# A change to a kernel

A Trainium2 kernel in raw Bass. Each change is traced through the code before it is run; then its result is given, and at the end why.

## The inputs

From the reference program:

~~~python
D_MODEL = 1024
BATCH = 1
SEQ = 256
DEPTH = 2
DEC_BATCH = 1
DEC_SEQ = 512
PAST_LEN = 128
N_MIXERS = 2
D_FF = 2816
FFN_RESIDUAL_WEIGHT = 0.5
CONV_WIDTH = 31
CONV_HALF = CONV_WIDTH // 2
N_HEADS = 8
QK_NOPE_DIM = 128
QK_ROPE_DIM = 64
V_HEAD_DIM = 128
Q_LORA_RANK = 384
KV_LORA_RANK = 256
ROPE_THETA = 10000.0
Q_BLOCK = 128
NORM_EPS = 1e-6
kernel_name = 'hybrid_conformer_mla_encoder'
_drawn_inputs = setup_inputs
def setup_inputs(seed: int = 0) -> dict:
    key = jax.random.key(seed)
    ks = iter(jax.random.split(key, 64))
    def w(shape, fan_in):
        return jax.random.normal(next(ks), shape, jnp.float32) * fan_in ** -0.5
    def g(n):
        return 1.0 + 0.01 * jax.random.normal(next(ks), (n,), jnp.float32)
    def b(n):
        return 0.01 * jax.random.normal(next(ks), (n,), jnp.float32)
    p = {}
    p['x_prompt'] = jax.random.normal(next(ks), (BATCH, SEQ, D_MODEL), jnp.float32)
    p['x_sample'] = jax.random.normal(next(ks), (DEC_BATCH, DEC_SEQ, D_MODEL), jnp.float32)
    def add_ffn(prefix):
        p[prefix + '_pre_g'] = g(D_MODEL)
        p[prefix + '_w_gate'] = w((D_MODEL, D_FF), D_MODEL)
        p[prefix + '_w_up'] = w((D_MODEL, D_FF), D_MODEL)
        p[prefix + '_w_down'] = w((D_FF, D_MODEL), D_FF)
        p[prefix + '_post_g'] = g(D_MODEL)
    add_ffn('l0_ffn1')
    p['l0_mix_pre_g'] = g(D_MODEL)
    p['l0_conv_w_pw1'] = w((D_MODEL, 2 * D_MODEL), D_MODEL)
    p['l0_conv_b_pw1'] = b(2 * D_MODEL)
    p['l0_conv_w_dw'] = w((CONV_WIDTH, D_MODEL), CONV_WIDTH)
    p['l0_conv_b_dw'] = b(D_MODEL)
    p['l0_conv_ln_g'] = g(D_MODEL)
    p['l0_conv_ln_b'] = b(D_MODEL)
    p['l0_conv_w_pw2'] = w((D_MODEL, D_MODEL), D_MODEL)
    p['l0_conv_b_pw2'] = b(D_MODEL)
    p['l0_mix_post_g'] = g(D_MODEL)
    add_ffn('l0_ffn2')
    add_ffn('l1_ffn1')
    p['l1_mix_pre_g'] = g(D_MODEL)
    p['l1_mla_w_dq'] = w((D_MODEL, Q_LORA_RANK), D_MODEL)
    p['l1_mla_q_norm_g'] = g(Q_LORA_RANK)
    p['l1_mla_w_uq'] = w((Q_LORA_RANK, N_HEADS * (QK_NOPE_DIM + QK_ROPE_DIM)), Q_LORA_RANK)
    p['l1_mla_w_dkv'] = w((D_MODEL, KV_LORA_RANK + QK_ROPE_DIM), D_MODEL)
    p['l1_mla_kv_norm_g'] = g(KV_LORA_RANK)
    p['l1_mla_w_uk'] = w((KV_LORA_RANK, N_HEADS * QK_NOPE_DIM), KV_LORA_RANK)
    p['l1_mla_w_uv'] = w((KV_LORA_RANK, N_HEADS * V_HEAD_DIM), KV_LORA_RANK)
    p['l1_mla_w_o'] = w((N_HEADS * V_HEAD_DIM, D_MODEL), N_HEADS * V_HEAD_DIM)
    p['l1_mix_post_g'] = g(D_MODEL)
    add_ffn('l1_ffn2')
    return p
def setup_inputs(seed=0):
    import zlib
    import numpy as np
    out = dict(_drawn_inputs(seed))
    spreads = {}
    factors = {'l0_ffn1_pre_g': 7.749,
     'l0_ffn1_post_g': 8.0,
     'l0_mix_pre_g': 7.321,
     'l0_conv_b_pw1': 4.33,
     'l0_conv_ln_g': 5.233,
     'l0_conv_ln_b': 4.063,
     'l0_mix_post_g': 7.168,
     'l0_ffn2_pre_g': 8.0,
     'l0_ffn2_post_g': 8.0,
     'l1_ffn1_pre_g': 8.0,
     'l1_ffn1_post_g': 8.0,
     'l1_mix_pre_g': 8.0,
     'l1_mla_q_norm_g': 8.0,
     'l1_mla_kv_norm_g': 8.0,
     'l1_mix_post_g': 64.0,
     'l1_ffn2_pre_g': 64.0,
     'l1_ffn2_post_g': 64.0,
     'l0_conv_b_dw': 4.219,
     'l0_conv_b_pw2': 3.575}
    for name, (base, spread) in spreads.items():
        noise = np.random.default_rng([zlib.crc32(name.encode()), seed]).standard_normal(out[name].shape)
        drawn = base * np.exp(spread * noise) if base else spread * noise
        out[name] = __import__('jax').numpy.asarray(drawn.astype(out[name].dtype))
    for name, factor in factors.items():
        out[name] = (out[name] * factor).astype(out[name].dtype)
    return out
~~~

## The kernel

This version passes the check below. Parts that the changes do not touch are left out, as marked.

~~~python
from contextlib import ExitStack
import concourse.bass as bass
from concourse import mybir
F32 = mybir.dt.float32
F32R = mybir.dt.float32r
I32 = mybir.dt.int32
ALU = mybir.AluOpType
ACT = mybir.ActivationFunctionType
AX_X = mybir.AxisListType.X
P = 128
D_MODEL = 1024
KT = D_MODEL // P
D_FF = 2816
PROMPT, SAMPLE = 256, 512
TOK = PROMPT + SAMPLE
TILES = TOK // P
HALF = TOK // 2
WIDE = 512
EPS = 1e-6
SUBS = ("ffn", "conv", "ffn", "ffn", "mla", "ffn")
CHUNKS = D_FF // P
FFN_BLOCKS = ((0, 4), (4, 2), (6, 4), (10, 4), (14, 4), (18, 4))
PLAIN = 4
FFNS = [b for b, kind in enumerate(SUBS) if kind == "ffn"]
ROW_BLOCKS = ((0, 4), (4, 4))
TAPS = 31
PE_TAPS = (0, 4, 4, 4, 5, 6, 8, 11)
POOL_TAPS = (9, 9, 9, 9, 8, 8, 8, 10)
DVE_TAPS = [TAPS - p - g for p, g in zip(PE_TAPS, POOL_TAPS)]
CHAINED = [sum(DVE_TAPS[:c]) for c in range(9)]
PRODUCTS = [sum(POOL_TAPS[:c]) for c in range(9)]
POOLED = [sum(g - 1 for g in POOL_TAPS[:c]) for c in range(9)]
PAD = TAPS // 2
SEG = PROMPT + 2 * PAD
PADDED = SEG + SAMPLE + 2 * PAD
CONV_OUT = PADDED - 2 * PAD
PART = CONV_OUT // 2
CIN_SLOTS = 4
HEADS = 8
NOPE, ROPE, VDIM = 128, 64, 128
Q_RANK, KV_RANK = 384, 256
QT, KVT = Q_RANK // P, KV_RANK // P
LAT = QT + KVT + 1
KV_COLS = KV_RANK + ROPE
PAIRS = HEADS // 2
# ... lines 46 to 51 stand in the diff
PROJ_NO = {item: n for n, item in enumerate(PROJ)}
SEED = float(0x5F3759DF - (1 << 31))
ROOT_GAIN = 1024.0 / 27.0
def square_scale(count, factor=1.0):
    return ROOT_GAIN / factor / float(count) ** 0.5
def root_eps(factor=1.0):
    return EPS * (ROOT_GAIN / factor) ** 2
def factor(b):
    return 0.5 if SUBS[b] == "ffn" else 1.0
RING = 8
MLA_SLOTS = (0, 1, 2, 3, 4, 5, 6, 7, 0, 1, 2, 3, 0, 1, 2, 3, 0, 1, 2, 4, 5, 6, 7)
DQ, LATENT_W = 0, 4
QN_UNIT, KV_UNIT = (3, 9, 11, 13), (8, 10, 12, 14)
UNIT0, SLOT, LOADED, UNIT, SUM_NO = [], [], [], {}, {}
def place_units():
    for b, kind in enumerate(SUBS):
        UNIT0.append(len(SLOT))
        free, turn = [list(range(4)), list(range(4, 8))], 0
        def group(names, loaded=4, after=(0, 1, 2, 3)):
            slots = free[turn % 2]
            for i, name in enumerate(names):
                UNIT[name] = len(SLOT)
                SLOT.append(slots[i])
                LOADED.append(i < loaded)
            free[turn % 2] = [slots[i] for i in after]
            return turn + 1
        if kind == "mla":
            SLOT.extend(MLA_SLOTS)
            LOADED.extend([True] * len(MLA_SLOTS))
        elif kind == "conv":
            for i in range(0, 3 * KT, 4):
                turn = group([("conv", i + k) for k in range(4)])
        else:
            for c0, n in FFN_BLOCKS:
                for c in range(c0, c0 + n, 2):
                    if c < PLAIN:
                        turn = group([("column", b, c + k, g) for k in range(2) for g in range(2)])
                    else:
                        for g in range(2):
                            SUM_NO[len(SLOT)] = len(SUM_NO)
                            turn = group([("pair", b, c, g, k) for k in range(4)], 2, (0, 2, 3, 1))
                turn = group([("row", b, c, h) for h in range(2) for c in range(c0, c0 + n, 2)], 4,
                             (0, 1, 2, 3) if n == 4 else (2, 3, 0, 1))
place_units()
UNITS = len(SLOT)
LOADS = [sum(SLOT[i] == SLOT[u] and LOADED[i] for i in range(u + 1)) for u in range(UNITS)]
WHERE = [sum(LOADED[:u]) for u in range(UNITS)]
TASKS = []
for _u in range(UNITS):
    TASKS += ([("sums", _u)] if _u in SUM_NO else []) + [("split", _u)]
def blocks(b):
    return FFN_BLOCKS if SUBS[b] == "ffn" else ROW_BLOCKS
def column_unit(b, c):
    return UNIT0[b] + 2 * c if SUBS[b] == "conv" else UNIT["column", b, c, 0]
def row_unit(b, c, h=0):
    if SUBS[b] == "ffn":
        return UNIT["row", b, c // 2 * 2, h]
    return UNIT0[b] + (2 * KT if SUBS[b] == "conv" else 15) + c
VEC = {}
_col = 0
for _name, _n in (("b_pw1", 2 * KT), ("b_dw", KT), ("ln_g", KT), ("ln_b", KT), ("w_dw", KT * TAPS)):
    VEC[_name] = _col
    _col += _n
VECS = _col
PRE_ROW, POST_ROW, PW2_ROW, Q_ROW, KV_ROW, ROWS = 0, 6, 12, 13, 14, 15
PRODUCTS7 = (("A11", "B11"), ("S2", "T2"), ("A12", "B21"), ("S3", "T3"), ("S1", "T1"), ("A22", "T4"), ("S4", "B22"))
PAIR_UNIT = {"B11": (0, 0), "B21": (0, 1), "T3": (1, 0), "B22": (1, 1), "T1": (2, 0), "T2": (2, 1), "T4": (3, 0)}
PAIR_BANKS = ((0, 1, 2), (3, 6, 7))
PAIR_OUT = ((2, 2, 0, 1), (4, 5, 1, 0), (5, 6, 0, 0), (6, 7, 1, 1))
SUM_STEPS = [(1, "h"), (1, "l"), (1, "s"), (3, "h"), (3, "l"), (3, "s"), (1, "p"), (2, "h"),
# ... lines 122 to 131 left out
Q_KEYS = [(0, PROMPT) if t < 2 else (PROMPT, SAMPLE) for t in range(TILES)]
# ... lines 133 to 471 left out
def trunk(nc, x_in, weights, vectors, rows, rope_in, ident_in, y_out, x_kept):
    work = plan()
    with ExitStack() as ctx:
# ... lines 475 to 487 left out
        xn = sbuf("xn", [P, 2, KT, TOK], F32R)
# ... lines 489 to 503 left out
        soft = sbuf("soft", [P, 4, 3])
# ... lines 505 to 507 left out
        sums = {1: over("sum1", [P, 2, 4, HALF], spare, F32R), 2: over("sum2", [P, 2, 4, HALF], spot["x"], F32R),
                3: over("sum3", [P, 2, 4, HALF], spot["x"] + block_bytes, F32R), 4: xn[:, :, 0:4, 0:HALF]}
        raw_sums = {i: over(f"raw_sum{i}", [P, 2, 4, HALF], at) for i, at in (
            (1, spare), (2, spot["x"]), (3, spot["x"] + block_bytes))}
        raw_sums[4] = over("raw_sum4", [P, 2, KT, TOK], spot["xn"])[:, :, 0:4, 0:HALF]
# ... lines 513 to 516 left out
        y_gained = over("y_gained", [P, D_MODEL], spot["xn"])
# ... lines 518 to 530 left out
        val2 = over("val", [P, 2, 2, TILES, VDIM], spot["w_stage"] + 4 * D_MODEL * 4, F32R)
        probs_end = spare + 3 * SAMPLE * 4 + 2 * KEYS * 2 * P * 4
        val = [[val2[:, 0, i] for i in range(2)], [val2[:, 1, i] for i in range(2)],
# ... lines 534 to 536 left out
        probs = over("probs", [P, 3, SAMPLE], spare)
# ... lines 538 to 543 left out
        ps = ctx.enter_context(nc.psum_tensor("ps", [P, 8, WIDE], F32))
# ... lines 545 to 568 left out
        rq_full, rq_done, rq_turn_full, qr_hi, qr_done = (
            sem(n) for n in ("rq_full", "rq_done", "rq_turn_full", "qr_hi", "qr_done"))
        proj_full, proj_hi, proj_done = sem("proj_full"), sem("proj_hi"), sem("proj_done")
        s_full, s_max, s_nmax, s_exp, s_inv, p_done = (
            sem(n) for n in ("s_full", "s_max", "s_nmax", "s_exp", "s_inv", "p_done"))
        pt_full, pt_hi, pt_done = sem("pt_full"), sem("pt_hi"), sem("pt_done")
        pv_full, o_hi, o_done, stored = sem("pv_full"), sem("o_hi"), sem("o_done"), sem("stored")
        def cols(half):
            return slice(half * HALF, (half + 1) * HALF)
        def toks(t):
            return slice(t * P, (t + 1) * P)
        def half_row(h):
            return slice(h * WIDE, (h + 1) * WIDE)
# ... lines 582 to 588 left out
        def input_block(name, i, k):
            if name[0] == "S":
                return sums[int(name[1])][:, i, k, :]
            return xn[:, i, 4 * (int(name[2]) - 1) + k, cols(2 - int(name[1]))]
        def sum_parts(b, i, part):
            def block(n, j):
                return (sums[n][:, j] if isinstance(n, int) else
                        xn[:, j, 4 * (int(n[1]) - 1):4 * int(n[1]), cols(2 - int(n[0]))]).bitcast(F32)
# ... lines 597 to 628 left out
        def qr(h, i, rows_, cols_):
            return xn[rows_, i, h + 1, cols_] if h + 1 < HEADS else qr7[i][rows_, cols_]
        def own_rows(h):
            return slice(h % 2 * ROPE, (h % 2 + 1) * ROPE)
        def rope_places(t):
            def places(i):
                even = [(xn[0:ROPE, i, 1:8:2, toks(t)], (0, 4))]
                odd = [(xn[ROPE:P, i, 2:7:2, toks(t)], (0, 3)), (qr7[i][ROPE:P, toks(t)].rearrange(
# ... lines 637 to 641 left out
        def proj_places(no):
# ... lines 643 to 648 left out
            return [([val[(2 * at + e) % 3][j][:, 2 * i:2 * i + 2, :] for j in range(2)], heads[:, :, e, :])
# ... lines 650 to 716 left out
        def _(pool):
            done = [0, 0]
            for kind, *at in work.steps:
# ... lines 720 to 723 left out
                if kind == "rope_q" and at[0] < 4:
# ... lines 725 to 727 left out
                    for h in (2 * at[0], 2 * at[0] + 1):
                        other = own_rows(h + 1)
                        for i in range(2):
# ... lines 731 to 733 left out
                            pool.memset(qr(h, i, other, slice(0, TOK)).bitcast(F32), 0.0).then_inc(blanks, 1)
# ... lines 735 to 781 left out
                elif kind == "back":
                    t, = at
                    for i in range(2):
                        k = slice(4 * i, 4 * i + 4)
                        pool.wait_ge(ln_hi, 2 * t + i + 1)
                        pool.tensor_tensor(xn[:, 1, k, toks(t)], zs[:, t % 2, k, :], xn[:, 0, k, toks(t)].bitcast(F32),
                                           ALU.subtract).then_inc(ln_done, 1)
        @block.tensor
        def _(pe):
            def mm3(out, a, m, start, stop):
                pe.matmul(out, a[0], m[0], start=start, stop=False)
                pe.matmul(out, a[0], m[1], start=False, stop=False)
                return pe.matmul(out, a[1], m[0], start=False, stop=stop)
# ... lines 795 to 800 left out
            def up(b, c, half, part, q):
# ... lines 802 to 810 left out
                for k in range(4 * part, 4 * part + 4):
                    for g in range(2):
                        mm = mm3(ps[:, bank + g, 0:HALF], unit(u + g, k * P, P), both(xn, k, cols(half)),
                                 k == 0, k == KT - 1)
                if part == 1:
                    mm.then_inc(up_full, 1)
            def winograd(b, c, g, i, m):
# ... lines 818 to 830 left out
                for k in range(4):
                    mm = mm3(ps[:, PAIR_BANKS[g][i % 3], 0:HALF], unit(u + unit_, column * WIDE + k * P, P),
                             [input_block(a, j, k) for j in range(2)], k == 0, k == 3)
                mm.then_inc(pair_full, 1)
            def down(b, n, t, h, j, d):
# ... lines 836 to 846 left out
                else:
                    pe.wait_ge(o_done, 3 * (c0 + nc_ - 1) + t // 2 + 1)
# ... lines 849 to 857 left out
                for k in range(nc_):
# ... lines 859 to 865 left out
                    else:
                        src, w = both(xn, c0 + k, toks(t)), unit(row_unit(b, c0 + k), h * WIDE, WIDE)
                    mm = mm3(ps[:, out_bank(last, j), :], src, w, k == 0, k == nc_ - 1)
                mm.then_inc(out_full, 1)
            def turn(b, t):
                no = norm_no(b, t)
                pe.wait_ge(xn_ready, no + 1)
                for i in range(2):
# ... lines 874 to 879 left out
                    for k in range(4):
                        mm = pe.transpose(ps[:, turn_bank(t) + i, k * P:(k + 1) * P],
                                          y[:, t, (4 * i + k) * P:(4 * i + k + 1) * P], ident[:, :])
                    mm.then_inc(turn_full, 1)
            def taps(c):
# ... lines 885 to 891 left out
                for i in range(PE_TAPS[c]):
                    at = tap_in(c, TAPS - PE_TAPS[c] + i)
                    for a in range(2):
                        mm = pe.matmul(taps_sum(c)[:, a, :], tap_w[:, c % 2, i, :], at[:, a * PART:(a + 1) * PART],
                                       start=i == 0, stop=i == PE_TAPS[c] - 1)
                mm.then_inc(taps_full, 1)
            def stats(t):
# ... lines 899 to 902 left out
                for k in range(KT):
                    mm = pe.transpose(ps[:, base + k // 4, k % 4 * P:(k % 4 + 1) * P], co[:, k, toks(t)], ident[:, :])
                mm.then_inc(ln_full, 1)
            def back(t):
                base = LN_BANKS[t % 3]
                for i in range(2):
                    pe.wait_ge(ln_xh, 2 * t + i + 1)
                    for k in range(4 * i, 4 * i + 4):
                        mm = pe.transpose(ps[:, base + i, k % 4 * P:(k % 4 + 1) * P],
                                          xh[:, t % 2, k * P:(k + 1) * P], ident[:, :])
                    mm.then_inc(ln_back, 1)
            def latent(which, t, i):
                pe.wait_ge(turn_done, 2 * norm_no(4, t + 1))
                pe.wait_ge(w_split, UNIT0[4] + (3 if which == "q" else 7))
                if i < 4:
                    pe.wait_ge(y_done, work.out_end[3] - 5 + i)
                else:
                    pe.wait_ge(lat_done, i - 3)
                n = Q_RANK if which == "q" else KV_COLS
                for k in range(KT):
                    w = flat(0, 3, k * n, n) if which == "q" else flat(4, 8, k * n, n)
                    mm = mm3(ps[:, i % 4, 0:n], both(xn, k, toks(t)), w, k == 0, k == KT - 1)
                mm.then_inc(lat_full, 1)
            def lat_turn(which, t):
                pe.wait_ge(lat_done, work.lat[which, t] + 1)
                if t == 0:
                    pe.wait_ge(turn_done, 2 * norm_no(4, 5))
                else:
                    last = {3: ("q", 5), 4: ("kv", 2), 5: ("kv", 3)}.get(t, (which, t - 1)) if which == "kv" else (which, t - 1)
                    pe.wait_ge(lat_turned, work.lat_turn[last] + 1)
                bank, c0 = lat_bank(which, t), 0 if which == "q" else Q_RANK
                for k in range(3):
                    src = key_tok[t] if c0 + k * P == Q_RANK + KV_RANK else lat_tok[:, t, c0 + k * P:c0 + (k + 1) * P]
                    mm = pe.transpose(ps[:, bank, k * P:(k + 1) * P], src, ident[:, :])
                mm.then_inc(lat_turn_full, 1)
            def rope_q(t):
                pe.wait_ge(lat_turned, work.lat_turn["q", t] + 1)
                pe.wait_ge(w_split, UNIT0[4] + 8)
                if t < 2:
                    pe.wait_ge(lat_done, 9 + t)
                else:
                    pe.wait_ge(rq_done, t - 1)
                for k in range(QT):
                    mm = mm3(ps[:, t % 2, :], both(lat, k, toks(t)), flat(4, 8, KT * KV_COLS + k * WIDE, WIDE),
                             k == 0, k == QT - 1)
                mm.then_inc(rq_full, 1)
            def rope_turn(t):
                pe.wait_ge(rq_done, t + 1)
                if t >= 2:
                    pe.wait_ge(qr_done, t - 1)
                for p in range(PAIRS):
                    mm = pe.transpose(ps[:, 6 + t % 2, p * P:(p + 1) * P], act_out[:, t % 2, p * P:(p + 1) * P],
                                      ident[:, :])
                mm.then_inc(rq_turn_full, 1)
            def proj(no):
                what, at, i = PROJ[no]
                bank, p, e = 2 + no % 2, at if what == "v" else at // 2, at % 2 * P
                if no < 2:
                    pe.wait_ge(lat_done, 11 + no)
                    pe.wait_ge(lat_turned, work.lat_turn["q", 3 * no + 2] + 1)
                else:
                    pe.wait_ge(proj_done, no - 1)
                    pe.wait_ge(lat_turned, 2 * TILES)
                u = UNIT0[4] + (QN_UNIT if what == "q" else KV_UNIT)[p]
                pe.wait_ge(w_split, u + 1)
                if what == "q":
                    for k in range(QT):
                        mm = mm3(ps[:, bank, 0:HALF], unit(u, k * 2 * P + e, P), both(lat, k, cols(i)),
                                 k == 0, k == QT - 1)
                elif what == "k":
                    for k in range(KVT):
                        mm = mm3(ps[:, bank, 0:HALF], unit(u, k * 4 * P + e, P), both(lat, QT + k, cols(i)),
                                 k == 0, k == KVT - 1)
                else:
                    for t in (2 * i, 2 * i + 1):
                        for k in range(KVT):
                            mm = mm3(ps[:, bank, t % 2 * 2 * P:(t % 2 + 1) * 2 * P], both(lat, QT + k, toks(t)),
                                     unit(u, k * 4 * P + 2 * P, 2 * P), k == 0, k == KVT - 1)
                mm.then_inc(proj_full, 1)
            def score(n):
                h, t = n // 6, n % 6
                k0, nk = Q_KEYS[t]
# ... lines 985 to 996 stand in the diff
                    False, True).then_inc(s_full, 1)
            def probs_turn(n):
                nk = Q_KEYS[n % 6][1]
                pe.wait_ge(p_done, n + 1)
                if n >= 2:
                    pe.wait_ge(pt_done, n - 1)
                for k in range(nk // P):
                    mm = pe.transpose(ps[:, 4 + n % 2, k * P:(k + 1) * P], probs[:, n % 3, k * P:(k + 1) * P],
                                      ident[:, :])
                mm.then_inc(pt_full, 1)
            def value(j):
                h = j // 3
                k0, nk = Q_KEYS[2 * (j % 3)]
# ... lines 1010 to 1019 stand in the diff
            for kind, *at in work.steps:
                if kind == "up":
                    up(*at)
                elif kind == "pair":
                    winograd(*at)
                elif kind == "down":
                    down(*at)
                elif kind == "turn":
                    turn(*at)
                elif kind == "taps":
                    taps(*at)
                elif kind == "stats":
                    stats(*at)
                elif kind == "back":
                    back(*at)
                elif kind == "latent":
                    latent(*at)
                elif kind == "lat_turn":
                    lat_turn(*at)
                elif kind == "rope_q":
                    rope_q(*at)
                elif kind == "rope_turn":
                    rope_turn(*at)
                elif kind == "proj":
                    proj(*at)
                elif kind == "score":
                    score(*at)
                elif kind == "probs_turn":
                    probs_turn(*at)
                elif kind == "value":
                    value(*at)
        @block.scalar
        def _(act):
            def split(u):
                s, n, first = SLOT[u], unit_columns(u), sum_group(u)
                if first is None or u == first:
                    act.wait_ge(w_loaded[s], 16 * LOADS[u])
                else:
                    act.wait_ge(w_sum, 4 * SUM_NO[first] + (0, 3, 2, 4)[u - first])
                act.activation(w_hi[:, s, 0:n], w_stage[:, s, 0:n], ACT.Copy).then_inc(w_rounded, 1)
            def up(b, c, half, part, q):
                if part == 0:
                    return
                bank = 2 * (q % 2)
                act.wait_ge(up_full, q + 1)
                if SUBS[b] == "conv":
                    if q - work.up_start[b] >= 2:
                        act.wait_ge(up_done, q - 1)
                    act.activation(act_out[:, q % 2, 0:HALF], ps[:, bank + 1, 0:HALF], ACT.Sigmoid,
                                   bias=v("b_pw1", KT + c)).then_inc(act_done, 1)
                else:
                    act.activation(act_out[:, q % 2, 0:HALF], ps[:, bank, 0:HALF], ACT.Silu).then_inc(act_done, 1)
            def take(b, c, half, q):
                c0 = max(s for s, _ in FFN_BLOCKS if s <= c)
                act.wait_ge(prod_done, ffn_no(b, q) + 1)
                act.activation(hid[:, 0, c - c0, cols(half)], ps[:, 2 * (q % 2) + 1, 0:HALF], ACT.Copy
                               ).then_inc(h_hi, 1)
            def winograd(b, c, g, i, m):
                no = m // 2
                if i == 0:
                    act.wait_ge(pair_full, 7 * m + 1)
                    if m > 0:
                        act.wait_ge(pair_sum, 7 * m)
                    act.activation(first_p[:, :], ps[:, PAIR_BANKS[g][0], 0:HALF], ACT.Copy).then_inc(pair_first, 1)
                elif i in (2, 4, 5, 6):
                    o = (2, 4, 5, 6).index(i)
                    _, n, chunk, half = PAIR_OUT[o]
                    if g == 0:
                        act.wait_ge(pair_sum, 7 * m + n)
                        act.activation(gates[o], gates[o], ACT.Silu).then_inc(gate_done, 1)
                    else:
                        act.wait_ge(pair_prod, 4 * no + o + 1)
                        act.activation(hid[:, 0, hid_chunk(c) + chunk, cols(half)], ps[:, PAIR_BANKS[1][i % 3], 0:HALF],
                                       ACT.Copy).then_inc(pair_hi, 1)
            def block_sum(b, n):
                i, part = SUM_STEPS[n]
                if part == "s":
                    act.wait_ge(sum_step, 16 * FFNS.index(b) + n + 1)
                    act.activation(sums[i][:, 0], raw_sums[i][:, 1], ACT.Copy).then_inc(sum_hi, 1)
# ... lines 1099 to 1118 left out
                    act.wait_ge(*squares[0])
                squared(act.activation(junk[:, :], x[:, t, :], ACT.Square, scale=square_scale(D_MODEL),
                                       accum_out=stat[:, 1, t, 0:1]), x_sq, norm_no(b, t) + 1)
            def enter(t):
                act.wait_ge(x_loaded[t], 16)
                square_x(0, t)
            def pre(b, t):
                if b > 0:
                    x_square(b, t)
            def x_square(b, t):
                act.wait_ge(x_done, norm_no(b - 1, t) + 1)
                square_x(b, t)
            def turn(b, t):
                for i in range(2):
                    act.wait_ge(turn_full, 2 * norm_no(b, t) + i + 1)
                    act.activation(xn[:, 0, 4 * i:4 * i + 4, toks(t)], ps[:, turn_bank(t) + i, :].rearrange(
                        "p (a n) -> p a n", a=4), ACT.Copy).then_inc(turn_hi, 1)
            def tap_weights(c):
                if c >= 3:
                    act.wait_ge(taps_full, c - 2)
                for i in range(PE_TAPS[c]):
                    ins = act.activation(tap_w[:, c % 2, i, :], ident[:, :], ACT.Copy,
                                         scale=v("w_dw", c * TAPS + TAPS - PE_TAPS[c] + i))
                ins.then_inc(tap_w_ready, 1)
            def product(c, k):
                n = PRODUCTS[c] + k
                act.wait_ge(up_done, work.q[1, c, 1] + 1)
                act.wait_ge(*squares[0])
                if n >= 3:
                    c_ = max(i for i in range(KT) if PRODUCTS[i] <= n - 3)
                    act.wait_ge(pool_added, POOLED[c_] + max(n - 3 - PRODUCTS[c_], 1))
                act.activation(tap_out[n % 3], tap_in(c, DVE_TAPS[c] + k), ACT.Copy,
                               scale=v("w_dw", c * TAPS + DVE_TAPS[c] + k)).then_inc(product_done, 1)
            def back(t):
                base = LN_BANKS[t % 3]
                for i in range(2):
                    act.wait_ge(ln_back, 2 * t + i + 1)
                    if t >= 2:
                        act.wait_ge(ln_done, 2 * (t - 1))
                    for k in range(4 * i, 4 * i + 4):
                        ins = act.activation(zs[:, t % 2, k, :], ps[:, base + i, k % 4 * P:(k % 4 + 1) * P],
                                             ACT.Silu, bias=v("ln_b", k), scale=v("ln_g", k))
                    ins.then_inc(ln_act, 1)
                    act.wait_ge(ln_act, 2 * t + i + 1)
                    act.activation(xn[:, 0, 4 * i:4 * i + 4, toks(t)], zs[:, t % 2, 4 * i:4 * i + 4, :], ACT.Copy
                                   ).then_inc(ln_hi, 1)
            def latent(which, t, i):
                n = Q_RANK if which == "q" else KV_RANK
                act.wait_ge(lat_full, i + 1)
                act.wait_ge(*squares[0])
                squared(act.activation(junk[:, 0:n], ps[:, i % 4, 0:n], ACT.Square, scale=square_scale(n),
                                       accum_out=stat[:, int(which == "kv"), t, 0:1]), lat_sq, i + 1)
            def lat_turn(which, t):
                k0, bank = 0 if which == "q" else QT, lat_bank(which, t)
                act.wait_ge(lat_turn_full, work.lat_turn[which, t] + 1)
                act.activation(lat[:, 0, k0:k0 + 3, toks(t)], ps[:, bank, 0:3 * P].rearrange(
                    "p (a n) -> p a n", a=3), ACT.Copy).then_inc(lat_hi, 1)
            def rope_turn(t):
                act.wait_ge(rq_turn_full, t + 1)
                for e, (hi, _) in enumerate(rope_places(t)):
                    for to, (p0, n) in hi:
                        ins = act.activation(to, turned_pairs(t, e, p0, n), ACT.Copy)
                ins.then_inc(qr_hi, 1)
            def proj(no):
                act.wait_ge(proj_full, no + 1)
                for (hi, _), src in proj_places(no):
                    ins = act.activation(hi, src, ACT.Copy)
                ins.then_inc(proj_hi, 1)
            def score(n):
                nk = Q_KEYS[n % 6][1]
# ... lines 1189 to 1195 stand in the diff
                act.wait_ge(pt_full, n + 1)
                if j >= 2:
                    act.wait_ge(pv_full, j - 1)
                act.activation(pt[j % 2][0][:, 0:nt, n % 2 * P:(n % 2 + 1) * P], ps[:, 4 + n % 2, 0:nt * P].rearrange(
                    "p (a n) -> p a n", a=nt), ACT.Copy).then_inc(pt_hi, 1)
# ... lines 1201 to 1207 stand in the diff
                    act.wait_ge(vec_loaded, 16)
                    vec_waited = True
                if kind == "split":
                    split(*at)
                elif kind == "up":
                    up(*at)
                elif kind == "pair":
                    winograd(*at)
                elif kind == "block_sum":
                    block_sum(*at)
                elif kind == "spill":
                    spill(*at)
                elif kind == "reload":
                    reload(*at)
                elif kind == "take":
                    take(*at)
                elif kind == "square":
                    square(*at)
                elif kind == "enter":
                    enter(*at)
                elif kind == "pre":
                    pre(*at)
                elif kind == "x_square":
                    x_square(*at)
                elif kind == "turn":
                    turn(*at)
                elif kind == "tap_w":
                    tap_weights(*at)
                elif kind == "product":
                    product(*at)
                elif kind == "back":
                    back(*at)
                elif kind == "latent":
                    latent(*at)
                elif kind == "lat_turn":
                    lat_turn(*at)
                elif kind == "rope_turn":
                    rope_turn(*at)
                elif kind == "proj":
                    proj(*at)
                elif kind == "score":
                    score(*at)
                elif kind == "probs_turn":
                    probs_turn(*at)
                elif kind == "value":
                    value(*at)
        @block.vector
        def _(dve):
            steps = [0]
            def stepped(ins):
                steps[0] += 1
                ins.then_inc(newton, 1)
            def inverse_root(c):
                dve.wait_ge(newton, steps[0])
                stepped(dve.tensor_scalar(c[3].bitcast(I32), c[2].bitcast(I32), -0.5, SEED, ALU.mult, ALU.add))
                dve.wait_ge(newton, steps[0])
                stepped(dve.tensor_scalar(c[4], c[3], c[3], c[2], ALU.mult, ALU.mult))
                dve.wait_ge(newton, steps[0])
                stepped(dve.tensor_scalar(c[5], c[4], -10.0 / 3.0, c[4], ALU.add, ALU.mult))
                dve.wait_ge(newton, steps[0])
                stepped(dve.tensor_scalar(c[6], c[5], 5.0, c[3], ALU.add, ALU.mult))
                dve.wait_ge(newton, steps[0])
                stepped(dve.tensor_scalar(c[4], c[6], c[6], c[2], ALU.mult, ALU.mult))
                dve.wait_ge(newton, steps[0])
                stepped(dve.tensor_scalar(c[7], c[4], -64.0 / 3.0, c[6], ALU.add, ALU.mult))
                dve.wait_ge(newton, steps[0])
            def inverse_root_each(pair_of_columns):
                steps_of = (lambda c: dve.tensor_scalar(c[3].bitcast(I32), c[2].bitcast(I32), -0.5, SEED, ALU.mult, ALU.add),
                            lambda c: dve.tensor_scalar(c[4], c[3], c[3], c[2], ALU.mult, ALU.mult),
                            lambda c: dve.tensor_scalar(c[5], c[4], -10.0 / 3.0, c[4], ALU.add, ALU.mult),
# ... lines 1278 to 1432 left out
            def turn(b, t):
                for i in range(2):
                    dve.wait_ge(turn_hi, 2 * norm_no(b, t) + i + 1)
                    dst = [xn[:, j, 4 * i:4 * i + 4, toks(t)] for j in range(2)]
# ... lines 1437 to 1491 left out
                stepped(dve.tensor_scalar(c[2], c[1], ROOT_GAIN ** 2, root_eps(), ALU.mult, ALU.add))
                inverse_root(c)
                if t >= 2:
                    dve.wait_ge(ln_back, 2 * (t - 1))
                for i in range(2):
                    dve.tensor_scalar(xh[:, t % 2, half_row(i)], ps[:, base + i, :], c[0], c[7],
                                      ALU.subtract, ALU.mult).then_inc(ln_xh, 1)
            parts = [0]
            def roped(ins):
                parts[0] += 1
                ins.then_inc(rope_part, 1)
            def lat_norm(which, t):
                q, i = which == "q", work.lat[which, t]
                n, which_stat, c0 = Q_RANK if q else KV_RANK, 0 if q else 1, 0 if q else Q_RANK
                two = slice(t, t + 2)
                src = ps[:, i % 4:i % 4 + 2, :]
                dve.wait_ge(lat_sq, i + 2)
                if not q:
                    k, at = src[:, :, KV_RANK:KV_COLS], ROPE // 2
                    tmp = keys[:, TILES:, :]
                    roped(dve.tensor_tensor(tmp[:, :, 0:ROPE], k, rope[:, two, 0, :], ALU.mult))
                    roped(dve.tensor_tensor(tmp[:, :, ROPE:ROPE + at], k[:, :, at:ROPE], rope[:, two, 1, 0:at], ALU.mult))
                    roped(dve.tensor_tensor(tmp[:, :, ROPE + at:], k[:, :, 0:at], rope[:, two, 1, at:], ALU.mult))
                both_c = [columns(which_stat, t + j) for j in range(2)]
                for c in both_c:
                    stepped(dve.tensor_scalar(c[2], c[0], root_eps(), None, ALU.add))
                inverse_root_each(both_c)
                if i == 0:
                    dve.wait_ge(lat_g_loaded, 32)
                for j in range(2):
                    ins = dve.scalar_tensor_tensor(lat_tok[:, t + j, c0:c0 + n], src[:, j, 0:n], both_c[j][7],
                                                   lat_g[:, c0:c0 + n], ALU.mult, ALU.mult)
                    if not q:
                        if j == 0:
                            dve.wait_ge(rope_part, parts[0])
                        a, b_ = (tmp[:, j, m * ROPE:(m + 1) * ROPE].rearrange("p (o n) -> p o n", o=1
                                                                              ).broadcast_to([P, 2, ROPE]) for m in range(2))
                        ins = dve.tensor_tensor(keys[:, t + j, :].rearrange("p (o n) -> p o n", o=2), a, b_, ALU.add)
                    ins.then_inc(lat_done, 1)
            def lat_turn(which, t):
                k0, bank = 0 if which == "q" else QT, lat_bank(which, t)
                dve.wait_ge(lat_hi, work.lat_turn[which, t] + 1)
                dve.tensor_tensor(lat[:, 1, k0:k0 + 3, toks(t)], ps[:, bank, 0:3 * P].rearrange("p (a n) -> p a n", a=3),
                                  lat[:, 0, k0:k0 + 3, toks(t)].bitcast(F32), ALU.subtract).then_inc(lat_turned, 1)
            def rope_q(t):
                at = ROPE // 2
                src = ps[:, t % 2, :].rearrange("p (h n) -> p h n", h=HEADS)
                tmp = act_out[:, t % 2, :].rearrange("p (h n) -> p h n", h=HEADS)
                def table(which, f, n):
                    return rope[:, t, which:which + 1, f:f + n].broadcast_to([P, HEADS, n])
                dve.wait_ge(rq_full, t + 1)
                if t >= 2:
                    dve.wait_ge(rq_turn_full, t - 1)
                roped(dve.tensor_tensor(tmp[:, :, 0:at], src[:, :, at:], table(1, 0, at), ALU.mult))
                roped(dve.tensor_tensor(tmp[:, :, at:], src[:, :, 0:at], table(1, at, at), ALU.mult))
                dve.wait_ge(rope_part, parts[0])
                roped(dve.tensor_tensor(src, src, table(0, 0, ROPE), ALU.mult))
                dve.wait_ge(rope_part, parts[0])
                dve.tensor_tensor(tmp, src, tmp, ALU.add).then_inc(rq_done, 1)
            def rope_turn(t):
                dve.wait_ge(qr_hi, t + 1)
                for e, places in enumerate(rope_places(t)):
                    for (hi, (p0, n)), (lo, _) in zip(*places):
                        ins = dve.tensor_tensor(lo, turned_pairs(t, e, p0, n), hi.bitcast(F32), ALU.subtract)
                ins.then_inc(qr_done, 1)
            def proj(no):
                dve.wait_ge(proj_hi, no + 1)
                for (hi, lo), src in proj_places(no):
                    ins = dve.tensor_tensor(lo, src, hi.bitcast(F32), ALU.subtract)
                ins.then_inc(proj_done, 1)
# ... lines 1562 to 1568 stand in the diff
                nk, s = Q_KEYS[n % 6][1], n % 3
                dve.wait_ge(s_exp, n + 1)
                dve.reciprocal(soft[:, 3, s:s + 1], soft[:, 2, s:s + 1]).then_inc(s_inv, 1)
                dve.wait_ge(s_inv, n + 1)
                dve.tensor_scalar(probs[:, s, 0:nk], probs[:, s, 0:nk], soft[:, 3, s:s + 1], None,
                                  ALU.mult).then_inc(p_done, 1)
            def probs_turn(n):
                nt, j = Q_KEYS[n % 6][1] // P, n // 2
                dve.wait_ge(pt_hi, n + 1)
                to = [pt[j % 2][i][:, 0:nt, n % 2 * P:(n % 2 + 1) * P] for i in range(2)]
                dve.tensor_tensor(to[1], ps[:, 4 + n % 2, 0:nt * P].rearrange("p (a n) -> p a n", a=nt),
                                  to[0].bitcast(F32), ALU.subtract).then_inc(pt_done, 1)
# ... lines 1581 to 1587 stand in the diff
                if kind == "glu" and not waited[0]:
                    dve.wait_ge(vec_loaded, 16)
                    waited[0] = True
                if kind == "lat_norm" and not waited[1]:
                    dve.wait_ge(rope_loaded, 16)
                    waited[1] = True
                if kind == "take":
                    take(*at)
                elif kind == "pair":
                    winograd(*at)
                elif kind == "block_sum":
                    block_sum(*at)
                elif kind == "down":
                    down(*at)
                elif kind == "post":
                    post(*at)
                elif kind == "root":
                    root(*at)
                elif kind == "scale":
                    scale(*at)
                elif kind == "pre":
                    pre(*at)
                elif kind == "norms":
                    norms(*at)
                elif kind == "turn":
                    turn(*at)
                elif kind == "glu":
                    glu(*at)
                elif kind == "chain":
                    chain(*at)
                elif kind == "convolved":
                    convolved(*at)
                elif kind == "stats":
                    stats(*at)
                elif kind == "lat_norm":
                    lat_norm(*at)
                elif kind == "lat_turn":
                    lat_turn(*at)
                elif kind == "rope_q":
                    rope_q(*at)
                elif kind == "rope_turn":
                    rope_turn(*at)
                elif kind == "proj":
                    proj(*at)
                elif kind == "score":
                    score(*at)
                elif kind == "divide":
                    divide(*at)
                elif kind == "probs_turn":
                    probs_turn(*at)
                elif kind == "value":
                    value(*at)
WEIGHT_SETS = (("ffn", "l0_ffn1_"), ("conv", "l0_conv_"), ("ffn", "l0_ffn2_"),
               ("ffn", "l1_ffn1_"), ("mla", "l1_mla_"), ("ffn", "l1_ffn2_"))
PRE = ("l0_ffn1_pre_g", "l0_mix_pre_g", "l0_ffn2_pre_g", "l1_ffn1_pre_g", "l1_mix_pre_g", "l1_ffn2_pre_g")
POST = tuple(n.replace("_pre_", "_post_") for n in PRE)
def kernel(**inputs):
    import numpy as np
    import concourse.bacc as bacc
    from concourse.bass_utils import run_bass_kernel_spmd
    a = {k: np.asarray(t) for k, t in inputs.items()}
    units = np.zeros((sum(LOADED), P, D_MODEL), np.float32)
    u = 0
    def put(t):
        nonlocal u
        t = t.reshape(P, -1)
        units[u, :, :t.shape[1]] = t
        u += 1
    def tiles(w):
# ... lines 1657 to 1727 left out
~~~

## The check

Each version is built for the chip and then run in the instruction-level simulator with its race detector on. The run must end, and the outputs must be finite and agree with the reference within bounds. A version can fail by a data race, a semaphore race, a deadlock, NaN or inf, wrong values, a read of memory that it has not written, or a refusal by the build. The simulator fills memory that was never written with NaN and refuses most reads of bytes that still belong to an earlier tile.

## Change 1, to the kernel above

~~~diff
--- before.py
+++ after.py
@@ -46,6 +46,7 @@
 SCALE = float(NOPE + ROPE) ** -0.5
 KEYS = SAMPLE // P
 QK = 6 * HEADS
+SCORE_BANKS = (0, 1, 7)
 PROJ_BEHIND = [[("v", h // 2, 2)] * (h % 2 == 0) + [(what, h + 1, i) for what in "qk" for i in range(2) if h + 1 < HEADS]
                + [("v", (h + 1) // 2, i) for i in range(2) if h % 2 == 1 and h + 1 < HEADS] for h in range(HEADS)]
 PROJ = [(what, 0, i) for what in "qkv" for i in range(2)] + [item for items in PROJ_BEHIND for item in items]
@@ -985,12 +986,12 @@
                 if t == 0:
                     pe.wait_ge(proj_done, PROJ_NO["k", h, 1] + 1)
                     pe.wait_ge(blanks, 2 * h + 2)
-                if n < 2:
-                    pe.wait_ge(rq_done, 5 + n)
+                if n < 3:
+                    pe.wait_ge(rq_done, min(5 + n, TILES))
                     pe.wait_ge(qr_done, TILES)
                 else:
-                    pe.wait_ge(s_exp, n - 1)
-                out, ks = ps[:, n % 2, 0:nk], slice(k0, k0 + nk)
+                    pe.wait_ge(s_exp, n - 2)
+                out, ks = ps[:, SCORE_BANKS[n % 3], 0:nk], slice(k0, k0 + nk)
                 mm3(out, [qn[:, h % 2, i, toks(t)] for i in range(2)],
                     [kn[:, h % 2, i, ks] for i in range(2)], True, False)
                 mm3(out, [qr(h, i, slice(0, P), toks(t)) for i in range(2)], [lat[:, i, LAT - 1, ks] for i in range(2)],
@@ -1010,10 +1011,10 @@
                 pe.wait_ge(pt_done, 2 * j + 2)
                 if j % 3 < 2:
                     pe.wait_ge(proj_done, PROJ_NO["v", h // 2, 2 * (j % 3)] + 1)
-                if j >= 2:
-                    pe.wait_ge(o_done, j - 1)
+                if j >= 1:
+                    pe.wait_ge(o_done, j)
                 for k in range(nk // P):
-                    mm = mm3(ps[:, 6 + j % 2, 0:2 * P], [val[h % 3][i][:, k0 // P + k, :] for i in range(2)],
+                    mm = mm3(ps[:, 6, 0:2 * P], [val[h % 3][i][:, k0 // P + k, :] for i in range(2)],
                              [pt[j % 2][i][:, k, :] for i in range(2)], k == 0, k == nk // P - 1)
                 mm.then_inc(pv_full, 1)
             pe.wait_ge(ident_loaded, 16)
@@ -1189,7 +1190,7 @@
                 act.wait_ge(s_nmax, n + 1)
                 if n >= 3:
                     act.wait_ge(pt_full, n - 2)
-                act.activation(probs[:, n % 3, 0:nk], ps[:, n % 2, 0:nk], ACT.Exp, bias=soft[:, 1, n % 3:n % 3 + 1],
+                act.activation(probs[:, n % 3, 0:nk], ps[:, SCORE_BANKS[n % 3], 0:nk], ACT.Exp, bias=soft[:, 1, n % 3:n % 3 + 1],
                                scale=SCALE, accum_out=soft[:, 2, n % 3:n % 3 + 1]).then_inc(s_exp, 1)
             def probs_turn(n):
                 nt, j = Q_KEYS[n % 6][1] // P, n // 2
@@ -1201,7 +1202,7 @@
             def value(j):
                 act.wait_ge(pv_full, j + 1)
                 q0 = j % 3 * 2 * P
-                act.activation(xn[:, 0, j // 3, q0:q0 + 2 * P], ps[:, 6 + j % 2, 0:2 * P], ACT.Copy).then_inc(o_hi, 1)
+                act.activation(xn[:, 0, j // 3, q0:q0 + 2 * P], ps[:, 6, 0:2 * P], ACT.Copy).then_inc(o_hi, 1)
             vec_waited = False
             for kind, *at in work.steps:
                 if kind == "up" and SUBS[at[0]] == "conv" and not vec_waited:
@@ -1562,7 +1563,7 @@
             def score(n):
                 nk, s = Q_KEYS[n % 6][1], n % 3
                 dve.wait_ge(s_full, n + 1)
-                dve.tensor_reduce(soft[:, 0, s:s + 1], ps[:, n % 2, 0:nk], AX_X, ALU.max).then_inc(s_max, 1)
+                dve.tensor_reduce(soft[:, 0, s:s + 1], ps[:, SCORE_BANKS[n % 3], 0:nk], AX_X, ALU.max).then_inc(s_max, 1)
                 dve.wait_ge(s_max, n + 1)
                 dve.tensor_scalar(soft[:, 1, s:s + 1], soft[:, 0, s:s + 1], -SCALE, None, ALU.mult).then_inc(s_nmax, 1)
             def divide(n):
@@ -1581,7 +1582,7 @@
             def value(j):
                 q0 = j % 3 * 2 * P
                 dve.wait_ge(o_hi, j + 1)
-                dve.tensor_tensor(xn[:, 1, j // 3, q0:q0 + 2 * P], ps[:, 6 + j % 2, 0:2 * P],
+                dve.tensor_tensor(xn[:, 1, j // 3, q0:q0 + 2 * P], ps[:, 6, 0:2 * P],
                                   xn[:, 0, j // 3, q0:q0 + 2 * P].bitcast(F32), ALU.subtract).then_inc(o_done, 1)
             waited = [False, False]
             for kind, *at in work.steps:
~~~

### Trace

**Step 1. The hunks in order.**
- Constants: new `SCORE_BANKS = (0, 1, 7)`.
- PE `score`: the entry branch widens from `n < 2` to `n < 3`. It waits `rq_done` for `min(5 + n, TILES)`, and later `s_exp` for n - 2 instead of n - 1. Output moves from bank n % 2 to `SCORE_BANKS[n % 3]`.
- PE `value`: waits `o_done` for j from j = 1. Output moves from bank 6 + j % 2 to bank 6.
- ACT `score`: the exp reads the new score bank.
- ACT `value`: the copy reads bank 6.
- DVE `score`: the max reads the new score bank.
- DVE `value`: the subtraction reads bank 6.

**Step 2. Do all sides name the same bank?**
For scores, PE writes `ps[:, SCORE_BANKS[n % 3], 0:nk]`; the DVE max and the ACT exp read exactly that. n = 0, 1, 2, 3 gives banks 0, 1, 7, 0. n = 24 gives 0, and n = 45, 46, 47 give 0, 1, 7. For values, all three engines name bank 6. nk is at most 512 fp32, which is one whole bank, and 2*P = 256 columns fit too. No reader is left on an old index.

**Step 3. Score reuse of a bank: is the count n - 2 enough?**
Score n overwrites the bank of score n - 3. `s_exp` rises once per exp, so exp n - 3 finishing makes it n - 2.
- n = 3 waits `s_exp` 1, which is exp 0 on bank 0.
- n = 24 waits 22, which is exp 21 on bank 0.
- n = 47 waits 45, which is exp 44 on bank 7 (44 % 3 = 2).

The DVE max of the same bank comes before that exp: the exp waits `s_nmax`, which follows `s_max`. Both readers are therefore finished. The wait is exact, with no slack and no shortage.

**Step 4. Does the looser wait expose `soft` or `probs`?**
These have three slots, n % 3, and PE now runs one score further ahead.
- `soft[:, 0]` and `soft[:, 1]`: DVE score n waits `s_full` n + 1. PE reached that after `s_exp` n - 2, so exp n - 3 has read its bias, and the tensor_scalar that read slot 0 came before it.
- `soft[:, 2]` and `probs`: exp n still waits `pt_full` n - 2, that is, transpose n - 3. That transpose waited `p_done` n - 2, behind both the reciprocal and the multiply of n - 3.
- `soft[:, 3]`: reciprocal n waits `s_exp` n + 1, and that exp already stands behind `p_done` n - 2.

The three-slot buffers had their own guards, so the old n - 1 wait was not carrying them.

**Step 5. First use of banks 0, 1 and 7 by scores.**
Banks 0 and 1 held `rope_q` t in bank t % 2, which DVE reads and rewrites in place. n = 0 waits `rq_done` 5, so t = 4 in bank 0 is finished. n = 1 waits 6, so t = 5 in bank 1 is finished. n = 2 asks min(7, 6) = 6, which is reachable; a bare 7 would never come.

Bank 7 is written by `rope_turn` t = 1, 3, 5 through `6 + t % 2`. Its readers are ACT (`qr_hi`) and then DVE, which waits `qr_hi` and raises `qr_done`. n = 2 waits `qr_done` TILES = 6, so every reader of bank 7 is done.

`lat_bank` is not printed, but proj from no = 2 waits `lat_turned` 2*TILES on this same PE queue, and score 0 waits `proj_done` for `("k", 0, 1)`, which is no 3. All latent transposes are therefore evacuated before any score.

**Step 6. Bank 6 with one slot.**
Value j waits `o_done` j, which is the DVE subtraction of value j - 1. That subtraction waits `o_hi` j, so the ACT copy is also finished.
- j = 1 waits 1, j = 12 waits 12, and j = 23 waits 23.
- j = 0 has no such wait. Its earlier tenant in bank 6 is `rope_turn` t = 4, covered by the `qr_done` 6 that score 0 waited on earlier in the PE queue.

Could a value meet a score? Bank 7 belongs only to scores now, so the two never meet.

**Step 7. Does `start` clear another group's bits?**
Per the Trainium skill's PSUM page, a first matmul clears the written bits of the whole 2 KiB bank over the quadrants it writes. The six `mm3` matmuls of a score run consecutively, and so do those of one value, within a single bank. The other traffic is proj in 2 and 3 and probs transposes in 4 and 5. No two open groups share a bank.

**Step 8. Can the tighter value wait close a cycle?**
PE, ACT and DVE all walk `work.steps`, one common list. PE value j now needs DVE value j - 1 and ACT value j - 1, which are earlier entries. To reach them, ACT and DVE need only entries before value j, whose PE parts are also earlier in PE order. The `s_exp` wait became weaker, and `rq_done` 6 was already demanded by n = 1. The cost is a stall on PE, with no cycle.

Semaphore counts: `o_done`, `s_exp` and `rq_done` still have one increment site each among the printed lines, in order, and all waits are thresholds on running totals.

**Step 9. `xn`, `qn`, `kn` and `pt` with scores further ahead.**
Value of head h writes xn chunk h, which is qr of head h - 1. The Trainium skill's tensor engine page says matmuls complete in program order, so `pv_full` follows scores of head h - 1 that stand earlier in the PE queue. `proj_full` covers the `qn` and `kn` slots in the same way. `pt[j % 2]` is guarded by `pv_full` j - 1, which is untouched.

**Step 10. The output projection that follows.**
`down` of the mla sub waits `o_done` 3*(c0+nc_-1) + t // 2 + 1: 22, 23 or 24 for the last block. Its bank is `out_bank(last, j)`, whose definition and further waits are left out, as is the plan's order.

The late tenants changed. Score 47 is now in bank 7; values 22 and 23 are both in bank 6. If a `down` with only `o_done` 23 wrote bank 6 after value 23 was issued, DVE could still be reading it.

For bank 7, any `down` after PE value 23 is safe: that value waits `pt_done` 48, which stands behind `s_exp` 48. A `down` waiting `o_done` 24 is safe for both banks. The printed lines show no `down` entering bank 6 earlier; this remains a residual risk.

**Step 11. Operand legality.**
The shapes and engines of the PSUM operands are unchanged. DVE and ACT read at most one PSUM tensor each. `SCORE_BANKS` is a module constant defined before `trunk`.

**Step 12. Weighing.**
Every printed hand-over has a matching wait with the right count. The riskiest new access is score 2 in bank 7 after the rope transposes, closed by `pe.wait_ge(qr_done, TILES)`; its reuse is closed by `pe.wait_ge(s_exp, n - 2)`. The one possible fault is a data race between an output projection and bank 6 or 7 in unprinted lines. The forecast is a pass.

Verdict before the run: it passes the check (chance of passing: 83 in 100).

### Result

The version passed the check.

## Why change 1 passed

A near version failed with a data race:

~~~text
PsumBankConflict: PSUM bank conflict (core 0): Activation READ(ps) and the earlier PE WRITE(ps) both use PSUM bank 6, partitions 0-31, and nothing orders them: the earlier instruction is PE instruction #11014 and engine Activation is only synchronized with PE instructions through #11002.
Prior Instruction I-16112 :  PE Matmult out=[dt.float32@ps_set+3328:[[4096, 128], [1, 256]]] in=[dt.float32r@pt1_hi_98_set+768:[[1024, 128], [1, 256]], dt.float32r@val_90_set+2944:[[3072, 128], [1, 128]]] start_tensor_calc=False stop_tensor_calc=True tile_size=(128, 128) tile_position=(0, 0)  update:S[pv_full]++1
[cut]
~~~

From that version to this one:

~~~diff
--- before.py
+++ after.py
@@ -1012,8 +1012,8 @@
                 if j % 3 < 2:
                     pe.wait_ge(proj_done, PROJ_NO["v", h // 2, 2 * (j % 3)] + 1)
-                if j >= 2:
-                    pe.wait_ge(o_done, j - 1)
+                if j >= 1:
+                    pe.wait_ge(o_done, j)
                 for k in range(nk // P):
-                    mm = mm3(ps[:, 6, j % 2 * 2 * P:(j % 2 + 1) * 2 * P], [val[h % 3][i][:, k0 // P + k, :] for i in range(2)],
+                    mm = mm3(ps[:, 6, 0:2 * P], [val[h % 3][i][:, k0 // P + k, :] for i in range(2)],
                              [pt[j % 2][i][:, k, :] for i in range(2)], k == 0, k == nk // P - 1)
                 mm.then_inc(pv_full, 1)
@@ -1203,5 +1203,5 @@
                 act.wait_ge(pv_full, j + 1)
                 q0 = j % 3 * 2 * P
-                act.activation(xn[:, 0, j // 3, q0:q0 + 2 * P], ps[:, 6, j % 2 * 2 * P:(j % 2 + 1) * 2 * P], ACT.Copy).then_inc(o_hi, 1)
+                act.activation(xn[:, 0, j // 3, q0:q0 + 2 * P], ps[:, 6, 0:2 * P], ACT.Copy).then_inc(o_hi, 1)
             vec_waited = False
             for kind, *at in work.steps:
@@ -1583,5 +1583,5 @@
                 q0 = j % 3 * 2 * P
                 dve.wait_ge(o_hi, j + 1)
-                dve.tensor_tensor(xn[:, 1, j // 3, q0:q0 + 2 * P], ps[:, 6, j % 2 * 2 * P:(j % 2 + 1) * 2 * P],
+                dve.tensor_tensor(xn[:, 1, j // 3, q0:q0 + 2 * P], ps[:, 6, 0:2 * P],
                                   xn[:, 0, j // 3, q0:q0 + 2 * P].bitcast(F32), ALU.subtract).then_inc(o_done, 1)
             waited = [False, False]
~~~

The change gives scores a third PSUM bank by taking bank 7 from the values, so all 24 values share bank 6. The easiest place to break was that sharing. ACT reads the bank at `ps[:, 6, 0:2 * P], ACT.Copy` and DVE subtracts from it, while PE may already be at the next value. `if j >= 1: pe.wait_ge(o_done, j)` keeps it right: value j starts only after DVE's subtraction for j - 1, which itself waited `o_hi` j, so both readers are finished.

The near version kept `pe.wait_ge(o_done, j - 1)` from j = 2 and put the two values in different halves of bank 6, at `j % 2 * 2 * P`. The columns were disjoint, but the bank was one. Its message names an Activation read and a PE write in bank 6, partitions 0-31, unordered. The PE write is at column 256 (ps+3328 is 6 × 512 + 256), so an odd j; the read is likely the even neighbour's copy, which the message does not print. The rule, from the PSUM skill page and the message, is that two engines conflict by bank and quadrant, not by address.

Scores are held likewise: `pe.wait_ge(s_exp, n - 2)` follows exp n - 3, the last reader of that bank.

On a chip. No chip run of this version is shown, and a pass in the simulator leaves that open.

The trace in hindsight. The forecast was right. Step 6 decided it: `o_done` j covers DVE's read of value j - 1 and, through `o_hi`, ACT's; steps 3 and 5 do the same for scores. Recounted: score 3 waits `s_exp` 1, score 47 waits 45, value 23 waits `o_done` 23, and `min(5 + n, TILES)` gives 5, 6, 6. Step 4 ends by saying that the three-slot buffers had their own guards and that the old wait was not carrying them. In the printed lines `soft[:, 1]` is covered by PE's `s_exp` wait through `s_full`, as that step's own first bullet argues, and `n - 2` is enough for it; `soft[:, 0]` is touched only by DVE, whose own `s_max` wait in score n - 1 already covers it. Step 8's common order, step 9's claim on heads and step 10 rested partly on the left-out plan and `out_bank`; the pass settles step 10's doubt about an output projection meeting banks 6 or 7 for the simulator's run only. Step 6 closed the bank by its readers but did not say that separate columns would not have been enough.

To carry over. When a rotating PSUM buffer shrinks from two banks to one, check that the writer's wait now covers every engine's read of the immediately preceding use; splitting the bank by columns does not replace that wait.
